# A change to a kernel

A Trainium2 kernel in Tile. Each change is traced through the code before it is run; then its result is given, and at the end why.

## The inputs

From the reference program:

~~~python
D_MODEL = 1024
BATCH = 1
SEQ = 256
DEPTH = 1
MLA_HEADS = 8
MLA_NOPE = 64
MLA_ROPE = 32
MLA_V = 64
MLA_QK = MLA_NOPE + MLA_ROPE
MLA_Q_RANK = 256
MLA_KV_RANK = 128
RET_HEADS = 4
RET_DK = 64
RET_DV = 128
CHUNK = 128
Q_BLOCK = 128
D_FF = 4 * D_MODEL
ROPE_BASE = 10000.0
EPS = 1e-5
MLA_WIDTH = MLA_HEADS * MLA_V
RET_WIDTH = RET_HEADS * RET_DV
MIX_WIDTH = MLA_WIDTH + RET_WIDTH
ALPHA = (2.0 * DEPTH) ** 0.25
BETA = (8.0 * DEPTH) ** -0.25
IN_SPLITS = (MLA_Q_RANK, MLA_KV_RANK, MLA_ROPE,
             RET_HEADS * RET_DK, RET_HEADS * RET_DK, RET_WIDTH, RET_WIDTH)
IN_WIDTH = sum(IN_SPLITS)
IN_OFFSETS = tuple(int(v) for v in np.cumsum(IN_SPLITS)[:-1])
N_META = 16
DN_HEADS = 4
DN_HEAD_DIM = 128
DN_WIDTH = DN_HEADS * DN_HEAD_DIM
DN_CONV = 4
DN_CHUNK = 64
SB_HEADS = 8
SB_HEAD_DIM = 64
SB_WIDTH = SB_HEADS * SB_HEAD_DIM
SB_BLOCK = 128
N_BRANCH = 2
IN_COLS = 4 * DN_WIDTH + 2 * DN_HEADS + 3 * SB_WIDTH + N_BRANCH * D_MODEL
COL_DN_V0 = 2 * DN_WIDTH
def setup_inputs(seed=0):
    out = dict(first_inputs(seed))
    for name, value in second_inputs(seed + 1).items():
        if name != "x":
            out[name + "_2"] = value
    return out
def setup_inputs(seed=0):
    import zlib
    import numpy as np
    out = dict(_drawn_inputs(seed))
    spreads = {}
    factors = {'b_ada': 5.507,
     'mla_q_norm': 8.0,
     'w_uq': 5.159,
     'mla_kv_norm': 8.0,
     'ret_gn_g': 8.0,
     'ret_gn_b': 33.669,
     'ln2_b': 2.765,
     'meta_tokens_2': 4.302,
     'b_gate_2': 8.0,
     'dn_a_log_2': 4.862,
     'dn_norm_g_2': 8.0,
     'ln1_b_2': 2.687,
     'router_group_b_2': 28.537,
     'router_expert_b_2': 32.023,
     'ln2_b_2': 2.852}
    for name, (base, spread) in spreads.items():
        noise = np.random.default_rng([zlib.crc32(name.encode()), seed]).standard_normal(out[name].shape)
        drawn = base * np.exp(spread * noise) if base else spread * noise
        out[name] = __import__('jax').numpy.asarray(drawn.astype(out[name].dtype))
    for name, factor in factors.items():
        out[name] = (out[name] * factor).astype(out[name].dtype)
    return out
~~~

## The kernel

This version passes the check below. Parts that the changes do not touch are left out, as marked.

~~~python
import math
from functools import partial
from itertools import chain, cycle
from contextlib import ExitStack, nullcontext
import numpy as np
import concourse.bass as bass
from concourse import mybir
F32 = mybir.dt.float32
F32R = mybir.dt.float32r
I32 = mybir.dt.int32
AF = mybir.ActivationFunctionType
ALU = mybir.AluOpType
AX = mybir.AxisListType
P = 128
D = 1024
KD = D // P
T = 256
META = 16
TM = T + META
NH = 8
DFF = 4096
# ... lines 22 to 28 stand in the diff
RMS_EPS = 1e-6
ALPHA = 2.0 ** 0.25
NEG = -1e30
# ... lines 32 to 42 stand in the diff
CONSTS = {}
def _pack(parts, table):
    off, out = 0, []
    for name, a in parts:
        table[name] = (off, a.shape[1])
        off += a.shape[1]
        out.append(a)
    return np.ascontiguousarray(np.concatenate(out, axis=1))
def shape_constants():
# ... lines 52 to 100 left out
    first = [
# ... lines 102 to 109 left out
    third = [
        ("strict", (r < c).astype(f)),
        ("before4", np.tile(before(4), (P, 1))), ("before8", np.tile(before(8), (P, 1))),
        ("iota", np.tile(np.arange(1, CAP + 1, dtype=f), (P, 1))),
        ("tie", np.tile(-np.arange(NR, dtype=f), (P, 1))), ("tiec", -i[:, None].astype(f)),
        ("number", (i[:, None] + STATIC).astype(f)),
    ]
    second += [(f"lev{n}", m) for n, m in enumerate(levels)]
    return eye, _pack(first, CONSTS), _pack(second, CONSTS), _pack(third, CONSTS), hm
def layout(inp):
# ... lines 120 to 138 left out
    out["cols"] = _pack(parts, COLS)
    rows = [a["ln_in_g"], a["ln_in_b"], a["ln1_g"][0], a["ln1_b"][0], a["ln2_g"][0], a["ln2_b"][0],
            a["ln_emb_g_2"], a["ln_emb_b_2"], a["ln1_g_2"][0], a["ln1_b_2"][0], a["ln2_g_2"][0], a["ln2_b_2"][0]]
    out["rows"] = np.ascontiguousarray(np.stack(rows))
# ... lines 143 to 145 left out
    for n, v in enumerate((b_ada[2], b_ada[5])):
        brow[n, 0] = v[:512]
        brow[n, 64] = v[512:]
    for i, v in enumerate((b_ada[3], b_ada[4])):
# ... lines 150 to 152 left out
    def slabs(w, kc, n):
        r, c = w.shape[0] // (kc * P), w.shape[1] // n
# ... lines 155 to 187 left out
    gu = np.concatenate([a["expert_w_gate_2"][0].reshape(NE, D, FE), a["expert_w_up_2"][0].reshape(NE, D, FE)], axis=2)
    out["w_gu"] = slabs(gu.reshape(NE * D, 2 * FE), 4, 2 * FE).reshape(NE, 2, P, 2048)
    w = a["expert_w_down_2"][0].reshape(NE, 2, P, 2, 512).transpose(0, 2, 3, 1, 4)
    out["w_down"] = np.ascontiguousarray(w.reshape(NE, P, 2048))
    out["ident"], out["const1"], out["const2"], out["const3"], out["headmask"] = shape_constants()
    return out
class Core:
    def __init__(self, tc, es, ap, out, probe=None):
        self.tc, self.nc, self.ap, self.out = tc, tc.nc, ap, out
# ... lines 197 to 202 stand in the diff
        self.kp = self.pool(es, "keep")
    def pool(self, es, name, side=None):
        return es.enter_context(self.tc.tile_pool(name=name, bufs=1, side=side, reuse_waits="tile"))
    def psum(self, **streams):
        self.streams = {n: cycle(b) for n, b in streams.items()}
    def ps(self, name, ring="D"):
        self.n += 1
        return self.pp.tile([P, 512], F32, tag=f"bank{next(self.streams[ring])}", name=f"{name}_{self.n}", bufs=1)
    def work(self, shape, name, ring=None, dt=F32):
        self.n += 1
        if ring is None:
            ring = min(r for r in self.rings if isinstance(r, int) and r >= 4 * math.prod(shape))
        sp, rings = (self.sp, self.rings) if ring in self.rings else self.lasting
        return sp.tile([P] + list(shape), dt, tag=f"ring{ring}", name=f"{name}_{self.n}", bufs=rings[ring])
    def keep(self, shape, name, bufs, dt=F32):
        self.n += 1
        return self.kp.tile([P] + list(shape), dt, tag=name, name=f"{name}_{self.n}", bufs=bufs)
    def small(self, n=8, dt=F32):
        self.n += 1
        return self.sm.tile([P, n], dt, tag=f"s{n}", name=f"s{n}_{self.n}", bufs=24 if n <= 8 else 64 // n)
    def col(self, name, i=0, n=1):
        o, _ = COLS[name]
        return self.cols[:, o + i:o + i + n]
    def const(self, name):
        o, n = CONSTS[name]
        return self.cst[:, o:o + n]
    def load_consts(self, name):
        n = self.ap[name].shape[1]
# ... lines 231 to 235 left out
    def load(self, src, kc, n):
        t = self.raw(kc * n)
        self.nc.sync.dma_start(t, src)
# ... lines 239 to 244 left out
    def piece(self, parts, t, i, size, pool):
# ... lines 246 to 249 left out
        wp, bufs = (self.wx, 1) if self.wx and self.cuts % (SPLITS + 1) == 0 else (self.wp, SPLITS)
        h, l = (wp.tile([P, 1024], F32R, tag=x, name=f"{x}_{self.n}", bufs=bufs) for x in ("hi", "lo"))
# ... lines 252 to 254 left out
        parts.append((h, l))
    def pieces(self, parts, n):
        def get(k, cols):
            at = k * n + cols.start
            h, l = parts[at // 1024]
            o = at % 1024
            c = slice(o, o + cols.stop - cols.start)
            return h[:, c], l[:, c]
        return get
    def slab(self, src, kc, n):
        return self.split(self.load(src, kc, n), kc, n)
    def mm3(self, out, sh, sl, mh, ml, first, last):
        mm = self.nc.tensor.matmul
        mm(out, sh, mh, start=first, stop=False)
# ... lines 269 to 278 stand in the diff
        nc.vector.tensor_scalar(v[:, :n], var, eps, None, op0=ALU.add)
        r = self.small()
        nc.gpsimd.tensor_tensor(r[:, :n], v[:, :n], self.mhalf[:, :n], op=ALU.pow)
        return r[:, :n]
    def stats(self, src, rows=P, out=None):
        nc = self.nc
        self.n += 1
        st = self.sm.tile([P, 2, 6], F32, tag="bn", name=f"bn_{self.n}", bufs=4)
        for i in range(2):
            nc.vector.bn_stats(st[:rows, i, :], src[:rows, i * 512:(i + 1) * 512])
        s = self.small()
        nc.vector.bn_aggr(s[:rows, 0:2], st[:rows])
        nc.vector.tensor_scalar(s[:rows, 2:3], s[:rows, 1:2], EPS, None, op0=ALU.add)
        r = s[:rows, 3:4] if out is None else out
        nc.gpsimd.tensor_tensor(r, s[:rows, 2:3], self.mhalf[:rows, 0:1], op=ALU.pow)
        return s[:rows, 0:1], r
    def norm(self, out, src, rows=P, scalar=False):
        nc = self.nc
        mean, r = self.stats(src, rows)
        if scalar:
            b = self.small()[:rows, 0:1]
            nc.vector.scalar_tensor_tensor(b, mean, -1.0, r, op0=ALU.mult, op1=ALU.mult)
            nc.scalar.activation(out[:rows], src[:rows], AF.Identity, bias=b, scale=r)
        else:
            nc.vector.tensor_scalar(out[:rows], src[:rows], mean, r, op0=ALU.subtract, op1=ALU.mult)
    def spread(self, out, src, nm):
        nc = self.nc
        v, sq = self.small(), self.work([D], "sq", 2048, dt=mybir.dt.bfloat16)
        nc.scalar.activation(sq, src, AF.Square, bias=nm, accum_out=v[:, 0:1])
        nc.vector.tensor_scalar(v[:, 1:2], v[:, 0:1], 1.0 / D, EPS, op0=ALU.mult, op1=ALU.add)
        return nc.gpsimd.tensor_tensor(out, v[:, 1:2], self.mhalf[:, 0:1], op=ALU.pow).ins
    def norm_affine(self, out, src, g, b):
        nc = self.nc
        mean, r = self.stats(src)
        nc.vector.scalar_tensor_tensor(out, src, mean, g, op0=ALU.subtract, op1=ALU.mult)
        nc.vector.scalar_tensor_tensor(out, out, r, b, op0=ALU.mult, op1=ALU.add)
    def row(self, i, name, ring=None):
        t = self.work([D], name, ring)
        self.nc.sync.dma_start(t, self.ap["rows"][i:i + 1, :].to_broadcast([P, D]))
        return t
    def setup(self):
        nc, ap = self.nc, self.ap
        self.xin = [self.work([D], "x") for t in range(2)]
        self.cols = self.cp.tile([P, ap["cols"].shape[1]], F32, name="cols")
        nc.sync.dma_start(self.cols, ap["cols"])
# ... lines 324 to 326 left out
        self.ident = self.cp.tile([P, P], F32, name="ident")
        nc.scalar.dma_start(self.ident, ap["ident"])
# ... lines 329 to 338 left out
        self.xh = [self.work([D], "xh", "xh") for t in range(2)]
        for t in range(2):
            self.norm(self.xh[t], self.xin[t])
# ... lines 342 to 348 left out
    def masks(self):
        self.nc.scalar.copy(self.identr, self.ident)
        self.nc.scalar.copy(self.amask, self.const("amask"))
# ... lines 352 to 364 left out
    def angles(self):
# ... lines 366 to 371 left out
        inv, ph = self.const("inv"), self.const("phase")
# ... lines 373 to 389 left out
    def split_act(self, hi, lo, f):
        self.nc.vector.tensor_copy(hi, f)
        return self.nc.vector.tensor_tensor(lo, f, hi.bitcast(F32), op=ALU.subtract).ins
# ... lines 393 to 399 left out
    def proj_in(self):
        nc, ap = self.nc, self.ap
        acc = [self.ps("acc", "acc") for _ in range(6)]
        self.hT = [self.keep([KD, TM], f"hT{s}", 1, dt=F32R) for s in "hl"]
        hh, hl = self.hT
        def modulated(k):
# ... lines 406 to 412 left out
            rows = self.work([256], "adarow")
            copied = nc.scalar.copy(rows, pa[:, :256]).ins
            for j in range(2):
                self.mm(pa[:, 256 + j:257 + j], rows[:, j * P:(j + 1) * P], self.sel4)
# ... lines 417 to 422 left out
            px = self.ps("xT")
            for t in range(2):
                self.transpose(px[:, t * P:(t + 1) * P], self.xh[t][:, k * P:(k + 1) * P])
# ... lines 426 to 432 left out
        for k in range(KD):
            if k < KD - 1:
                last = modulated(k + 1)
                nxt = weights(k + 1)
# ... lines 437 to 456 left out
    def first_mixers(self, qc, krp, rr, sg, res):
        nc, ap = self.nc, self.ap
        hh, hl = self.hT
# ... lines 460 to 475 left out
        sq = self.work([3, T], "sq")
        nc.scalar.activation(sq, qc[:, 0:3, :], AF.Square)
        psum = self.ps("ss", "ret")
# ... lines 479 to 522 left out
        for _ in chain(ret, ada):
            pass
        return gt1
    def mla(self, i, uq, ukv, ch, cl, kr, vt):
        nc = self.nc
        scale = 96.0 ** -0.5
# ... lines 529 to 588 left out
    def retention(self, rr, rv, sg):
# ... lines 590 to 603 left out
        for h in range(4):
            rows = slice(64 * (h % 2), 64 * (h % 2) + 64)
# ... lines 606 to 615 left out
        on = [self.work([4, P], "on", "ret") for _ in range(2)]
# ... lines 617 to 637 left out
        for i in range(2):
# ... lines 639 to 643 left out
            for j in range(2):
                h = 2 * i + j
                nc.scalar.activation(f[:, h, :], pt[:, j * T:(j + 1) * T], AF.Identity, bias=self.col("gn_b", h),
                                     scale=self.col("gn_g", h))
        nc.vector.tensor_tensor(f, f, sg, op=ALU.mult)
        self.split_act(self.mT[1][:, 0], self.mT[1][:, 1], f)
    def gate_row(self, gt, n):
# ... lines 651 to 665 left out
        rows = self.work([512], "gtrow", "ada")
        nc.vector.tensor_tensor(rows, pa, br, op=ALU.add)
        for nh in range(2):
            pg = self.ps("gtb")
            self.mm(pg, self.const("bc")[:, nh * P:(nh + 1) * P], rows)
            nc.scalar.copy(gt[:, nh * 512:(nh + 1) * 512], pg)
    def mod2(self):
# ... lines 673 to 682 left out
        rows = self.work([512], "gtrow", "ada")
        nc.vector.tensor_tensor(rows, pa, br, op=ALU.add)
        self.gain = self.row(2, "rowg")
        for i in range(2):
            pg = self.ps("gtb")
# ... lines 688 to 702 left out
    def residuals(self, row, xh, ring=None):
# ... lines 704 to 712 left out
    def out_part(self, py, mT, t, w, j, first, last, halves=(0, 1)):
# ... lines 714 to 719 left out
    def attend_out(self, gt1, res):
        nc, ap = self.nc, self.ap
        mT = [[m[:, s, k, :] for s in range(2)] for m in self.mT for k in range(4)]
        py = [[self.ps("y", "acc") for _ in range(2)] for _ in range(2)]
# ... lines 724 to 747 left out
        for _ in range(4):
# ... lines 749 to 752 left out
        for _ in gate:
# ... lines 754 to 756 left out
        self.xh = res
# ... lines 758 to 763 left out
    def feed_forward(self, gt2):
        nc, ap = self.nc, self.ap
        hh, hl = self.hT
        load = lambda i: self.load(ap["w_ff1"][i], KD, 256)
        acc = [[self.ps("ff", "acc") for _ in range(2)] for _ in range(2)]
        nf = DFF // 256
        hidden = {}
        def first(n):
# ... lines 772 to 778 left out
            sq = self.work([512], "ffs")
# ... lines 780 to 794 left out
        for i in range(nf):
            last = first(i)
            if i == 2:
                res = self.xh
# ... lines 799 to 814 left out
        def split(after=None):
# ... lines 816 to 819 left out
        hh, hl = self.hT
# ... lines 821 to 828 left out
        xh = [self.keep([D], "xh", 2) for t in range(2)]
        self.re, diag = self.rs[:, 4:6], {}
        split()
        for t in range(2):
# ... lines 833 to 842 left out
            last = self.spread(rs[:, 0:1], res[t], s[:, 2:3])
# ... lines 844 to 851 left out
        self.xh = xh
# ... lines 853 to 875 left out
        return diag, self.nc.gpsimd.tensor_tensor(diag, self.ident, r.to_broadcast([P, P]), op=ALU.mult).ins
# ... lines 877 to 884 left out
    def embed(self):
        nc, ap = self.nc, self.ap
        hh, hl = (a.bitcast(F32) for a in self.hT)
# ... lines 888 to 906 left out
    def project(self, w, out, n=slice(0, TM)):
        last = None
        for last in self.products(w, out, n):
            pass
        return last
    def products(self, w, out, n=slice(0, TM)):
        hh, hl = self.hT
# ... lines 914 to 929 left out
            pd = [self.ps("dn") for _ in range(2)]
# ... lines 931 to 994 left out
    def inverse(self, N, rows, heads, terms, ring, Y=None):
# ... lines 996 to 1035 left out
    def delta_meta(self, q):
# ... lines 1037 to 1046 left out
        sq, ss = self.work([P], "sqm"), self.small()
# ... lines 1048 to 1091 left out
    def delta_chunk(self, c, q):
# ... lines 1093 to 1104 left out
        sq, ss = self.work([4, P], "sq", "T"), self.small()
# ... lines 1106 to 1126 left out
        last = v4(pr)[:, :, P - 1]
# ... lines 1128 to 1130 left out
        nc.vector.tensor_tensor(kd, last, d, op=ALU.subtract)
# ... lines 1132 to 1151 left out
        for h in range(4):
            sq = self.work([P], "sqq", 512)
# ... lines 1154 to 1161 left out
    def delta_step(self, c, q, before):
# ... lines 1163 to 1198 left out
        sq, ms, v = self.work([4, P], "osq", "O"), self.small()[:, :4], self.small()[:, :4]
        nc.scalar.activation(sq, o, AF.Square)
        nc.vector.tensor_reduce(ms, sq, axis=AX.X, op=ALU.add)
# ... lines 1202 to 1239 left out
    def stick(self):
# ... lines 1241 to 1244 left out
        def logits(h):
            rows = slice(64 * (h % 2), 64 * (h % 2) + 64)
# ... lines 1247 to 1313 left out
        self.psum(dn="234501", D="67")
# ... lines 1315 to 1324 left out
        self.psum(dn="234", sb="501", D="67")
# ... lines 1326 to 1342 left out
        for _ in fill:
# ... lines 1344 to 1347 left out
    def gates(self, i):
        pg = self.ps("gate")
# ... lines 1350 to 1354 left out
    def branches(self):
        nc, ap = self.nc, self.ap
        src = []
# ... lines 1358 to 1386 left out
    def mix_out(self):
        nc, ap = self.nc, self.ap
        res = self.xh
        mT = self.mT
        py = [[self.ps("y", "acc") for _ in range(2)] for _ in range(2)]
# ... lines 1392 to 1398 left out
        pl = self.ps("logits", "gu")
        pl = [pl[:, 64 * t:64 * t + 36] for t in range(2)]
        def turn(t, i):
# ... lines 1402 to 1405 left out
            self.turned = nc.scalar.copy(hr[t][:, 4 * i:4 * i + 4, :], px.rearrange("p (k t) -> p k t", k=4)).ins
        def logits(t, i):
            for k in range(4 * i, 4 * i + 4):
                self.mm(pl[t], hr[t][:, k, :], self.wr[:, k, :], k == 0, k == KD - 1)
        def norm(t):
            mean, r = self.stats(res[t], out=self.rs[:, 6 + t:7 + t])
            nc.vector.tensor_scalar(res[t], res[t], mean, r, op0=ALU.subtract, op1=ALU.mult)
        between = {(1, 0, 3): [(turn, 0, 0)], (1, 1, 2): [(turn, 0, 1), (norm, 0)],
                   (1, 1, 3): [(logits, 0, 0), (logits, 0, 1), (self.choose, 0, pl[0]), (turn, 1, 0)]}
        for t in range(2):
            for nh in range(2):
                n = slice(nh * 512, (nh + 1) * 512)
                for j in range(2, 4):
                    for f, *a in between.get((t, nh, j), ()):
                        f(*a)
                    self.out_part(py[t], mT, t, ws[j - 2], j, False, j == 3, [nh])
                nc.vector.tensor_tensor(res[t][:, n], res[t][:, n], py[t][nh], op=ALU.add)
# ... lines 1423 to 1425 left out
        self.places(0)
        logits(1, 1)
        norm(1)
        return res, pl
    def router(self):
# ... lines 1431 to 1435 left out
        for i, w in enumerate((wb, self.wr)):
            nc.vector.tensor_reduce(sums[:, i, :], w.rearrange("p k n -> p n k"), axis=AX.X, op=ALU.add)
        pb = self.ps("router", "dn")
# ... lines 1439 to 1444 left out
    def route_tiles(self):
# ... lines 1446 to 1449 left out
        self.place, self.differ = two(g[:, 0:64]), g[:, 64:128]
        self.mask, self.el, self.rk = two(self.identr[:, 0:64]), self.ones[:, 0:32], f[:, 112:120]
        self.cst, self.sums = self.cst3, [self.cp.tile([P, 8], F32, name=f"sums{t}") for t in range(2)]
    def choose(self, t, pl):
# ... lines 1454 to 1456 left out
        nc.vector.scalar_tensor_tensor(lg, pl, self.rs[:, 6 + t:7 + t], self.smallrow[:, 8:44], op0=ALU.mult, op1=ALU.add)
        def rank(r, l, n):
# ... lines 1459 to 1461 left out
            tt(d, d, self.const(f"before{n}"), op=ALU.is_gt)
            red(r, m, axis=AX.X, op=ALU.add)
        rank(oh, lg[:, 0:4], 4)
        nc.vector.tensor_scalar(oh, oh, 0.0, None, op0=ALU.is_equal)
        ge = lambda a: a.rearrange("p (g e) -> p g e", g=4)
        group = oh[:, :, None].to_broadcast([P, 4, 8])
        tt(ge(self.el), ge(lg[:, 4:36]), group, op=ALU.mult)
# ... lines 1469 to 1471 left out
        return tt(ge(self.mask[:, t, :]), group, self.chosen[:, t, None, :].to_broadcast([P, 4, 8]), op=ALU.mult).ins
    def counts(self, t):
        if not t:
            self.pc = self.ps("place")
# ... lines 1476 to 1479 left out
    def places(self, t):
        self.nc.vector.scalar_tensor_tensor(self.place[:, t, :], self.pc[:, 32 * t:32 * t + 32], 1.0,
                                            self.mask[:, t, :].bitcast(F32), op0=ALU.add, op1=ALU.mult)
    def weigh(self):
# ... lines 1484 to 1507 left out
        self.pick = self.picks(self.comb, STATIC)
        nc.scalar.activation(self.small()[:, 0:1], self.comb[:, 0, 0:1], AF.Silu)
    def picks(self, comb, n):
        nc = self.nc
        w = 2 * P + 2 * n
        pick = self.work([2, 2 * P + 2 * NR], "pick", "pick", dt=F32R)[:, :, :w]
        ends = slice(0, P), slice(w - P, w)
        for t in range(2):
            nc.scalar.copy(pick[:, t, ends[1 - t]], self.ident)
            nc.scalar.activation(pick[:, t, ends[t]], self.ident, AF.Copy, scale=0.0)
        self.split_weights(pick, comb, n)
        return pick
    def split_weights(self, pick, comb, n):
        for t in range(2):
            h, l = (pick[:, t, P + n * i:P + n * i + n] for i in range(2))
            self.split_act(h, l, comb[:, t, 0:n])
    def ranking(self):
        nc = self.nc
        pm = self.ps("count")
        for t in range(2):
            self.mm(pm[:, :NE], self.onesr, self.mask[:, t, :], t == 0, t == 1)
        pc = self.ps("countc")
        for t in range(2):
            self.mm(pc[:NR, 0:2], self.mask[:, t, STATIC:], self.onesr[:, 0:2], t == 0, t == 1)
        self.key = self.work([NR], "key", 512)
        nc.vector.scalar_tensor_tensor(self.key, pm[:, STATIC:NE], float(NE), self.const("tie"), op0=ALU.mult, op1=ALU.add)
        c = self.small()
        nc.vector.tensor_copy(c[:NR, 1:2], pc[:NR, 0:1])
        nc.vector.scalar_tensor_tensor(c[:NR, 0:1], c[:NR, 1:2], float(NE), self.const("tiec")[:NR], op0=ALU.mult, op1=ALU.add)
        one = self.work([NR], "one", 512)[:NR]
        nc.vector.scalar_tensor_tensor(one, self.key[:NR], c[:NR, 0:1], self.ones[:NR, 64:64 + NR], op0=ALU.is_ge,
                                       op1=ALU.mult, accum_out=c[:NR, 2:3])
        perm = self.work([NR], "perm", 512)[:NR]
        nc.vector.tensor_scalar(perm, self.const("iota")[:NR, 0:NR], c[:NR, 2:3], None, op0=ALU.is_equal)
        self.most = self.small()
        nc.vector.tensor_reduce(self.most[:, 0:1], pm[:, :NE], axis=AX.X, op=ALU.max)
        yield
        pp = self.ps("ranked")
        self.mm(pp[0:1, 0:NR], self.const("number")[:NR], perm)
        self.mm(pp[0:1, 32:32 + NR], c[:NR, 1:2], perm)
        pt = self.ps("turned")
        for i, a in enumerate((self.place, self.comb)):
            for t in range(2):
                self.transpose(pt[:NR, (2 * i + t) * P:(2 * i + t + 1) * P], a[:, t, STATIC:])
        self.ids = self.work([NR], "ids", 512, dt=I32)
        nc.vector.tensor_copy(self.ids[0:1], pp[0:1, 0:NR])
        nc.vector.tensor_scalar(self.most[0:1, 1:2], pp[0:1, 32 + TOP:33 + TOP], float(CAP // 2), None, op0=ALU.add)
        nc.vector.tensor_tensor(self.most[0:1, 0:1], self.most[0:1, 0:1], self.most[0:1, 1:2], op=ALU.max)
        turned = self.work([4, P], "turned", 2048)[:NR]
        nc.vector.tensor_copy(turned, pt[:NR].rearrange("p (i t) -> p i t", i=4))
        yield
        pr = self.ps("ranked")
        for i in range(4):
            self.mm(pr[:, 32 * i:32 * i + NR], turned[:, i, :], perm)
        self.ranked, comb = (self.work([2, NR], n, 512) for n in ("place", "comb"))
        for i, a in enumerate((self.ranked, comb)):
            nc.vector.tensor_copy(a, pr[:, 64 * i:64 * i + 64].rearrange("p (t n) -> p t n", t=2)[:, :, 0:NR])
        self.pick2 = self.picks(comb, NR)
        yield
    def moe(self, xh, pl):
        nc, ap = self.nc, self.ap
        hh, hl = self.hm = [self.keep([2, D], f"hT{s}", 1, dt=F32R) for s in "hl"]
        low = lambda eng, t, n: eng.tensor_tensor(hl[:, t, n], xh[t][:, n], hh[:, t, n].bitcast(F32), op=ALU.subtract)
        half = [slice(nh * 512, (nh + 1) * 512) for nh in range(2)]
        nc.scalar.copy(hh[:, 0], xh[0])
        low(nc.gpsimd, 0, slice(0, D))
        with self.tc.issue_after(self.turned):
            for n in half:
                nc.scalar.copy(hh[:, 1, n], xh[1][:, n])
        last = self.choose(1, pl[1])
# ... lines 1578 to 1588 stand in the diff
        rows = []
        for n in half:
            rows.append([self.work([512], f"row{x}", 2048) for x in "gb"])
            for r, x in enumerate(rows[-1]):
                nc.sync.dma_start(x, ap["rows"][8 + r:9 + r, n].to_broadcast([P, 512]))
        def residual(nh):
            n, (g, b) = half[nh], rows[nh]
            with self.tc.issue_after(self.turned):
# ... lines 1597 to 1603 stand in the diff
        at = lambda e: (lambda: slice(e, e + 1))
        def ranked(r):
            def get():
# ... lines 1607 to 1665 stand in the diff
                return g, [self.expert_part(ap["w_down"][e], eng) for e in before], at
            d = [self.expert_slot() for e in before]
            for nh in range(2):
                n = slice(nh * 1024, (nh + 1) * 1024)
                for a, e in zip(d, before):
                    (eng or self.nc.sync).dma_start(a[:, n], ap["w_down"][e, :, n].rearrange("o p n -> p (o n)"))
            d = [a.rearrange("p (k n) -> p k n", k=4) for a in d]
        return g, d, at
    def expert_slot(self, dt=F32):
        self.slots += 1
        at = self.slots % (EXP_SLOTS + self.raw_slots + MORE_SLOTS) - EXP_SLOTS
        if 0 <= at < self.raw_slots:
            return self.raw()
        pool, n = (self.ep, EXP_SLOTS) if at < 0 else (self.ex, MORE_SLOTS)
        return pool.tile([P, 2048], dt, tag="expert", name=f"expert_{self.slots}", bufs=n)
    def expert_part(self, src, eng=None):
# ... lines 1682 to 1705 stand in the diff
                for j in range(2):
# ... lines 1707 to 1722 stand in the diff
                pt = self.ps("PT")
                self.mm(pt[:, 0:wd], pl[0][:, s], pick[:, 0, :], True, False)
                self.mm(pt[:, 0:wd], pl[1][:, s], pick[:, 1, :], False, True)
                PT = self.work([2, P], "PT", "PT", dt=F32R)
# ... lines 1727 to 1748 stand in the diff
        a = self.work([FE], "a")
        nc.scalar.activation(a, pg[:, :FE], AF.Silu)
        nc.vector.tensor_tensor(a, pg[:, FE:], a, op=ALU.mult)
        pa = self.ps("aT")
        for j in range(2):
            self.transpose(pa[:, j * P:(j + 1) * P], a[:, j * P:(j + 1) * P])
        aT = self.work([2, P], "aT")
        self.turned = nc.vector.tensor_copy(aT, pa[:, :T].rearrange("p (j s) -> p j s", j=2)).ins
        return aT
    def down(self, aT, dn, nh):
        n = len(dn)
        py = self.ps("dn")
        for j in range(2):
            for e in range(n):
                r = slice(P // n * e, P // n * (e + 1))
                self.mm(py[r, :], aT[:, j, r], dn[e][:, 2 * nh + j, :], j == 0, j == 1)
        return py
    def weighted(self, py, w):
        nc = self.nc
        yh, yl = (self.work([512], f"y{s}", dt=F32R) for s in "hl")
        nc.scalar.mul(yh, py, w[:, 0:1])
        nc.vector.scalar_tensor_tensor(yl, py, w[:, 0:1], yh.bitcast(F32), op0=ALU.mult, op1=ALU.subtract)
        return yh, yl
    def scatter(self, PT, y, nh, acc, first, last):
        yh, yl = y
        for a in (yh, yl):
            for t in range(2):
                self.mm(acc[t][nh], PT[:, 1 - t, :], a, first and a is yh, last and a is yl)
    def add_half(self, res, acc):
        def add(nh):
            n = slice(nh * 512, (nh + 1) * 512)
            for t in range(2):
                self.nc.vector.scalar_tensor_tensor(res[t][:, n], acc[t][nh], 1.0, res[t][:, n], op0=ALU.mult, op1=ALU.add,
                                                    accum_out=self.sums[t][:, nh:nh + 1])
        return add
    def overflow(self, res):
        nc, tc, ap = self.nc, self.tc, self.ap
        cnt = self.cp.tile([P, 1], I32, name="count")
        nc.vector.tensor_copy(cnt[0:1], self.most[0:1, 0:1])
        n = nc.values_load(cnt[0:1, 0:1], min_val=0, max_val=T + CAP)
# ... lines 1789 to 1795 stand in the diff
                                    op=ALU.is_ge)
            nc.vector.tensor_reduce(had[:, STATIC:], d, axis=AX.X, op=ALU.add)
            nc.vector.tensor_scalar(had[:, STATIC:], had[:, STATIC:], TOP + 0.5, float(CAP // 2), op0=ALU.is_lt, op1=ALU.mult)
            nc.vector.tensor_scalar(had[:, STATIC:], had[:, STATIC:], float(CAP // 2), None, op0=ALU.add)
            nc.vector.tensor_tensor(place, place, had[:, None, :].to_broadcast([P, 2, NE]), op=ALU.subtract)
            for r in range(-(-(T - CAP // 2) // CAP)):
                if r:
# ... lines 1803 to 1812 stand in the diff
                        nc.vector.tensor_copy(a, tmp)
            self.last_norm(res)
# ... lines 1815 to 1823 stand in the diff
            nc.scalar.activation(sq, res[t], AF.Square, bias=s[:, 2:3], accum_out=s[:, 3:4])
        for t in range(2):
            s = self.sums[t]
            nc.vector.scalar_tensor_tensor(x[:, t, :], res[t], s[:, 2:3], g, op0=ALU.add, op1=ALU.mult)
            nc.vector.tensor_scalar(s[:, 4:5], s[:, 3:4], 1.0 / D, EPS, op0=ALU.mult, op1=ALU.add)
            nc.gpsimd.tensor_tensor(s[:, 5:6], s[:, 4:5], self.mhalf[:, 0:1], op=ALU.pow)
# ... lines 1830 to 1834 left out
    def run(self):
        with ExitStack() as es:
            self.rawp, self.raw_slots = self.pool(es, "raw"), 3
            with ExitStack() as e:
                self.wp = self.pool(e, "weight")
                with ExitStack() as e1:
                    self.wx = self.pool(e1, "weight1")
                    self.rings, self.sp = RINGS_1, self.pool(e1, "work1")
                    self.psum(acc="012345", D="67")
                    self.setup()
                    parts = self.proj_in()
                    res = self.residuals(0, self.xh)
                    next(res)
                    self.psum(mla="2345", ret="01", D="67")
                    gt1 = self.first_mixers(*parts, res)
                    self.psum(acc="0167", D="2345")
                    self.streams["dn"] = self.streams["acc"]
                    gt2 = self.attend_out(gt1, self.xh)
# ... lines 1853 to 1859 left out
                self.ep = self.pool(es, "experts", "right")
                self.psum(acc="0145", D="6723")
                self.rings, self.sp = {}, None
                self.branches()
                self.psum(acc="0145", gu="3", D="672")
                xh, pl = self.mix_out()
            self.rings, self.sp = RINGS_3, self.pool(es, "work3")
            self.ex = self.pool(es, "more")
            self.moe(xh, pl)
_INS = ["x", "positions", "cols", "rows", "small", "brow", "w_ada1", "w_gate", "w_ada2", "w_in", "w_rv", "w_uq", "w_ukv", "w_out", "w_ff1", "w_ff2",
        "meta", "w_in2", "w_ba", "w_branch", "w_out2", "w_router", "w_gu", "w_down", "ident", "const1", "const2",
        "const3", "headmask"]
def kernel(**inputs):
    import concourse.bacc as bacc
# ... lines 1874 to 1880 stand in the diff
    with tile.TileContext(nc) as tc:
        with ExitStack() as es:
            Core(tc, es, ap, out).run()
    r = run_bass_kernel_spmd(nc, [{f"in_{n}": arrays[n] for n in _INS}], core_ids=[0])
    return r.results[0]["out_0"].reshape(1, T, D)
~~~

## The check

Each version is built for the chip and then run in the instruction-level simulator with its race detector on. The run must end, and the outputs must be finite and agree with the reference within bounds. A version can fail by a data race, a semaphore race, a deadlock, NaN or inf, wrong values, a read of memory that it has not written, or a refusal by the build. The simulator fills memory that was never written with NaN and refuses most reads of bytes that still belong to an earlier tile. Tile gives a tile its slot at its first write; tiles of one tag take their slots in the order in which the code first writes them, while other ready work may be reordered; a deadlock over slots is found when the kernel is built. The race detector takes semaphore waits and drains, with what follows from them, as order. Queue order serves between TensorE's matmuls and transposes, except in the row-tile case below; on another engine it does not order a compute instruction's write after an earlier compute instruction's read, whatever the distance. It also counts as data races, when nothing orders them, two engines on one PSUM bank and 32-partition quadrant, reads included; two matmuls from different row tiles of one tiling mode into one bank and quadrant; and two Pool instructions in which different Q7 cores both read or both write the same 16 partitions, the cores being counted from each operand's start partition. A wait on an engine's compute instruction covers its earlier compute instructions. Most reads of SBUF or PSUM bytes last written under another tensor's name are refused, padding included.

## Change 1, to the kernel above

~~~diff
--- before.py
+++ after.py
@@ -22,7 +22,7 @@
 NE = 32
 FE = 256
 CAP = 64
-STATIC, TOP = 8, 4
+STATIC, TOP = 6, 2
 NR = NE - STATIC
 ZW = 2 * META + 3 * P
 EPS = 1e-5
@@ -32,11 +32,10 @@
 PI = math.pi
 IN_COLS = 5640
 RINGS_1 = {8192: 2, 6688: 1, 4096: 5, 3072: 6, 2048: 5, 1024: 6, "xh": 2, "gt": 2, "trig": 1, "ada": 3, "ret": 6}
-RINGS_3 = {4096: 3, 2048: 4, 1024: 2, "P": 2, "PT": 4, "pick": 2, 512: 16}
-EXP_SLOTS, MORE_SLOTS = 11, 3
+RINGS_3 = {8192: 2, 2048: 4, 1024: 2, "P": 2, "PT": 4, "pick": 2, 512: 16}
+EXP_SLOTS, MORE_SLOTS = 11, 4
 SPLITS = 4
 FILL = 1
-GAPS = (1, 3, 5, 6, 7)
 RINGS_2 = {"T": 9, "o": 2}
 RINGS_M = {"P": 10, 6464: 1, "y": 12, "xp": 2, "O": 4, "S": 2, 512: 9, 1024: 1, 2048: 1, 4096: 3, 4352: 1, "u": 6}
 COLS = {}
@@ -197,6 +196,7 @@
         self.probe = probe or (lambda name, t: None)
         self.es = es
         self.n, self.slots, self.cuts, self.wx = 0, -1, 0, None
+        self.line = None
         self.cp = self.pool(es, "const")
         self.sm = self.pool(es, "small")
         self.pp = es.enter_context(self.tc.tile_pool(name="psum", bufs=1, space=bass.MemoryType.PSUM, reuse_waits="tile"))
@@ -269,10 +269,17 @@
         mm(out, sh, ml, start=False, stop=False)
         return mm(out, sl, mh, start=False, stop=last)
     def mm(self, out, lhsT, rhs, first=True, last=True):
-        self.nc.tensor.matmul(out, lhsT, rhs, start=first, stop=last)
+        with self.tc.issue_after(self.line) if self.line else nullcontext():
+            i = self.nc.tensor.matmul(out, lhsT, rhs, start=first, stop=last).ins
+        if self.line:
+            self.line = i
+        return i
     def transpose(self, out, src):
         n = src.partition_size()
-        self.nc.tensor.transpose(out, src, self.ident[:n, :n])
+        with self.tc.issue_after(self.line) if self.line else nullcontext():
+            i = self.nc.tensor.transpose(out, src, self.ident[:n, :n]).ins
+        if self.line:
+            self.line = i
     def rstd(self, var, eps, n=1):
         nc = self.nc
         v = self.small()
@@ -1578,11 +1585,11 @@
         self.counts(1)
         with self.tc.issue_after(last):
             low(nc.vector, 1, half[0])
-        first = []
+        passes, first = self.passes(), []
         for t in range(2):
             if t:
                 self.places(t)
-            first.append(self.select(self.place[:, t, 0:4], CAP))
+            first.append(self.select(passes[:2], t))
         with self.tc.issue_after(last):
             low(nc.vector, 1, half[1])
         acc = [[self.ps("moe", "acc") for _ in range(2)] for _ in range(2)]
@@ -1597,7 +1604,9 @@
                 for x in xh:
                     nc.vector.scalar_tensor_tensor(x[:, n], x[:, n], ALPHA, g, op0=ALU.mult, op1=ALU.mult)
                     nc.vector.scalar_tensor_tensor(x[:, n], b, ALPHA, x[:, n], op0=ALU.mult, op1=ALU.add)
-        self.experts(self.passes(), self.groups(), acc, self.add_half(xh, acc), first, self.ranking(), residual)
+        self.ordered = True
+        self.experts(passes, acc, self.add_half(xh, acc), first, self.ranking(), residual)
+        self.ordered, self.line = False, None
         self.last_norm(xh)
         self.overflow(xh)
     def passes(self):
@@ -1607,59 +1616,58 @@
                 n = self.nc.values_load(self.ids[0:1, r:r + 1], engines=[mybir.EngineType.SP], min_val=STATIC, max_val=NE - 1)
                 return bass.ds(n, 1)
             return get
-        static = [[at(e) for e in range(2 * p, 2 * p + 2)] for p in range(STATIC // 2)]
-        top = [[ranked(r) for r in range(2 * p, 2 * p + 2)] for p in range(TOP // 2)]
-        return static + top + [[ranked(r) for r in range(p, p + 4)] for p in range(TOP, NR, 4)]
-    def groups(self):
-        static = [(lambda t, e=e: self.place[:, t, e:e + 4], CAP, lambda: self.pick, STATIC, e) for e in range(0, STATIC, 4)]
-        rest = [(r, min(4, TOP - r), CAP) for r in range(0, TOP, 4)]
-        rest += [(r, min(8, NR - r), CAP // 2) for r in range(TOP, NR, 8)]
-        return static + [(lambda t, r=r, n=n: self.ranked[:, t, r:r + n], w, lambda: self.pick2, NR, r) for r, n, w in rest]
-    def experts(self, passes, groups, acc, done, first=None, ranking=None, residual=None, eng=None):
+        static = [([at(e), at(e + 1)], lambda t, e=e: self.place[:, t, e:e + 2], CAP, lambda: self.pick, STATIC, e)
+                  for e in range(0, STATIC, 2)]
+        def some(r, n):
+            return [ranked(i) for i in range(r, r + n)], lambda t: self.ranked[:, t, r:r + n], P // n, lambda: self.pick2, NR, r
+        top = [some(r, 2) for r in range(0, TOP, 2)]
+        rest = [some(r, 4) for r in range(TOP, NR, 4)]
+        return static + rest[:-1] + top + rest[-1:]
+    def experts(self, passes, acc, done, first=None, ranking=None, residual=None, eng=None):
         n = len(passes)
         x, pg, at = [], {}, {}
-        gathers = self.gathers(groups, x, first)
-        for _ in range(3):
-            next(gathers, None)
+        gathers = self.gathers(passes, x, first)
+        g = lambda: next(gathers, None)
+        for _ in range(4):
+            g()
+        r = (lambda: next(ranking, None)) if ranking else (lambda: None)
         y = {}
-        def down(p, nh):
-            return self.down(aT, dn, nh), x[p][2]
+        aT = dn = None
+        def down(p, dn):
+            for nh in range(2):
+                y[p, nh] = self.weighted(self.down(aT, dn, nh), x[p][2])
         def scatter(p, nh):
             self.scatter(x[p][1], y.pop((p, nh)), nh, acc, p == 0, p == n - 1)
         for p in range(n):
-            w, dn, at[p] = self.expert_weights(passes[p], at.get(p - 1), eng)
+            w, dn, at[p] = self.expert_weights(passes[p][0], at.get(p - 1), eng)
+            if p == 0:
+                between = {1: [g], 3: [r], 5: [self.weigh, r] if ranking else [], 7: [g, g]}
+                after = []
+            elif p == 1:
+                between = {1: [r, g], 5: [g, g], 7: [partial(residual, 0), partial(residual, 1)] if residual else []}
+                after = [g, g]
+            else:
+                between = {3: [g, g] if p % 2 else []}
+                after = [g, g] if p % 2 else [g, g, g]
+            pg[p] = self.gate_up(x[p][0], w, between)
             if p:
-                aT = self.hidden(pg.pop(p - 1))
-            g = lambda: next(gathers, None)
-            if ranking and p == 0:
-                r = lambda: next(ranking, None)
-                others = [g, g, r, self.weigh, r]
-            elif ranking and p == 1:
-                others = [g, partial(residual, 0), g, partial(residual, 1), g, g, g, g, r]
-            else:
-                others = [g] * (2 if p and p % 2 == 0 else 4)
-            if p > 1:
-                others += [partial(scatter, p - 2, nh) for nh in range(2)]
-            pg[p] = self.gate_up(x[p][0], w, others)
-            for f in others:
+                down(p - 1, dn)
+            aT = self.hidden(pg.pop(p))
+            for f in after:
                 f()
             if p:
                 for nh in range(2):
-                    y[p - 1, nh] = self.weighted(*down(p - 1, nh))
+                    scatter(p - 1, nh)
         p = n - 1
         _, dn, _ = self.expert_weights(None, at[p], eng)
-        aT = self.hidden(pg.pop(p))
-        for nh in range(2):
-            py = down(p, nh)
-            scatter(p - 1, nh)
-            y[p, nh] = self.weighted(*py)
+        down(p, dn)
         for nh in range(2):
             scatter(p, nh)
             done(nh)
     def expert_weights(self, experts, before, eng=None):
         ap, g, d, at = self.ap, None, None, None
         if experts is not None:
-            at = [f() for f in experts]
+            at = [get() for get in experts]
             g = [[self.expert_part(ap["w_gu"][e, i], eng) for e in at] for i in range(2)]
         if before is not None:
             if experts is not None:
@@ -1682,24 +1690,25 @@
         t = self.expert_slot()
         (eng or self.nc.sync).dma_start(t, src.rearrange("o p n -> p (o n)"))
         return t.rearrange("p (k n) -> p k n", k=4)
-    def select(self, place, width):
-        n = place.shape[1]
-        p = self.work([T], "P", "P", dt=F32R)[:, :n * width]
-        self.nc.vector.tensor_tensor(p.rearrange("p (e s) -> p e s", e=n),
-                                     self.const("iota")[:, None, :width].to_broadcast([P, n, width]),
-                                     place[:, :, None].to_broadcast([P, n, width]), op=ALU.is_equal)
+    def select(self, passes, t):
+        p = self.work([T], "P", "P", dt=F32R)
+        for i, (_, place, width, *_) in enumerate(passes):
+            n = P // width
+            self.nc.vector.tensor_tensor(p[:, i * P:(i + 1) * P].rearrange("p (e s) -> p e s", e=n),
+                                         self.const("iota")[:, None, :width].to_broadcast([P, n, width]),
+                                         place(t)[:, :, None].to_broadcast([P, n, width]), op=ALU.is_equal)
         return p
-    def gathers(self, groups, out, first=None):
+    def gathers(self, passes, out, first=None):
         nc = self.nc
         hh, hl = self.hm
-        places = lambda g: [self.select(g[0](t), g[1]) for t in range(2)]
-        nxt = first or places(groups[0])
-        yield
-        for q, (place, width, picked, np_, c0) in enumerate(groups):
-            pl = nxt
-            cols = pl[0].shape[1]
-            xT = [self.work([KD, P], "xT") for _ in range(cols // P)]
-            x = [[t] for t in xT]
+        groups = [passes[i:i + 2] for i in range(0, len(passes), 2)]
+        places = lambda g: [self.select(g, t) for t in range(2)]
+        for q, group in enumerate(groups):
+            pl = first if first and q == 0 else places(group)
+            yield
+            cols = P * len(group)
+            xT = self.work([KD, T], "xT")
+            x = [[xT[:, :, i * P:(i + 1) * P]] for i in range(len(group))]
             out += x
             for i in range(4):
                 px = self.ps("xT")
@@ -1707,16 +1716,15 @@
                     k = 2 * i + j
                     o = px[:, j * T:j * T + cols]
                     for t in range(2):
-                        self.mm(o, hh[:, t, k * P:(k + 1) * P], pl[t], t == 0, False)
-                        self.mm(o, hl[:, t, k * P:(k + 1) * P], pl[t], False, t == 1)
+                        self.mm(o, hh[:, t, k * P:(k + 1) * P], pl[t][:, :cols], t == 0, False)
+                        self.mm(o, hl[:, t, k * P:(k + 1) * P], pl[t][:, :cols], False, t == 1)
                     g, b = self.col("ln1_g2", k), self.col("ln1_b2", k)
-                    for s, a in enumerate(xT):
-                        if (s + j) % 2 if len(xT) == 1 else s:
-                            nc.vector.tensor_scalar(a[:, k, :], o[:, s * P:(s + 1) * P], g, b, op0=ALU.mult, op1=ALU.add)
-                        else:
-                            nc.scalar.activation(a[:, k, :], o[:, s * P:(s + 1) * P], AF.Identity, bias=b, scale=g)
+                    if j:
+                        nc.vector.tensor_scalar(xT[:, k, :cols], o, g, b, op0=ALU.mult, op1=ALU.add)
+                    else:
+                        nc.scalar.activation(xT[:, k, :cols], o, AF.Identity, bias=b, scale=g)
                 yield
-            for i in range(len(xT)):
+            for i, (_, _, width, picked, np_, c0) in enumerate(group):
                 s = slice(i * P, (i + 1) * P)
                 pick = picked()
                 wd = 2 * P + 2 * np_
@@ -1727,22 +1735,22 @@
                 nc.vector.tensor_copy(PT, pt[:, 0:2 * (P + 2 * np_)].rearrange("p (t n) -> p t n", t=2)[:, :, 0:P])
                 w = self.small()
                 for e in range(P // width):
-                    r, c = slice(width * e, width * (e + 1)), P + c0 + i * (P // width) + e
+                    r, c = slice(width * e, width * (e + 1)), P + c0 + e
                     nc.vector.tensor_copy(w[r, 1:2], pt[r, c + np_:c + np_ + 1])
                     nc.vector.tensor_tensor(w[r, 0:1], w[r, 1:2], pt[r, c:c + 1], op=ALU.add)
                 x[i] += [PT, w]
-                if i == len(xT) - 1 and q < len(groups) - 1:
-                    nxt = places(groups[q + 1])
                 yield
-    def gate_up(self, xT, gu, others):
+    def gate_up(self, xT, gu, between):
         n = len(gu[0])
         pg = self.ps("gu", "gu")
         for k in range(KD):
             for e in range(n):
                 r = slice(P // n * e, P // n * (e + 1))
-                self.mm(pg[r, :], xT[:, k, r], gu[k // 4][e][:, k % 4, :], k == 0, k == KD - 1)
-            if others and k in GAPS:
-                others.pop(0)()
+                i = self.mm(pg[r, :], xT[:, k, r], gu[k // 4][e][:, k % 4, :], k == 0, k == KD - 1)
+                if self.ordered and not self.line:
+                    self.line = i
+            for f in between.get(k, ()):
+                f()
         return pg
     def hidden(self, pg):
         nc = self.nc
@@ -1789,7 +1797,7 @@
         with tc.If(n > CAP):
             place, tmp = (self.work([2, NE], f"ov{i}") for i in range(2))
             nc.vector.tensor_copy(place, self.place)
-            d = self.work([NR, NR], "d", 4096)
+            d = self.work([NR, NR], "d", 8192)
             had = self.small(32)
             nc.vector.memset(had, float(CAP))
             nc.vector.tensor_tensor(d, self.key[:, None, :].to_broadcast([P, NR, NR]), self.key[:, :, None].to_broadcast([P, NR, NR]),
@@ -1803,10 +1811,10 @@
                     nc.vector.tensor_scalar(place, place, -float(CAP), None, op0=ALU.add)
                 with tc.For_i(0, NE // 4) as p:
                     acc = [[self.ps("ov", "acc") for _ in range(2)] for _ in range(2)]
-                    passes = [[lambda e=2 * i + j: bass.ds(4 * p + e, 1) for j in range(2)] for i in range(2)]
+                    passes = [([lambda e=2 * i + j: bass.ds(4 * p + e, 1) for j in range(2)],
+                               lambda t, e=2 * i: place[:, t, e:e + 2], CAP, lambda: self.pick, STATIC, 2 * i) for i in range(2)]
                     self.split_weights(self.pick, self.comb, STATIC)
-                    self.experts(passes, [(lambda t: place[:, t, 0:4], CAP, lambda: self.pick, STATIC, 0)], acc,
-                                 self.add_half(res, acc), eng=nc.gpsimd)
+                    self.experts(passes, acc, self.add_half(res, acc), eng=nc.gpsimd)
                     for a in (place, self.comb):
                         nc.vector.tensor_copy(tmp[:, :, :NE - 4], a[:, :, 4:])
                         nc.vector.tensor_copy(tmp[:, :, NE - 4:], a[:, :, :4])
@@ -1815,9 +1823,12 @@
     def last_norm(self, res):
         nc = self.nc
         x = self.expert_slot().rearrange("p (t n) -> p t n", t=2)
-        g, b = self.row(10, "rowg", 4096), self.row(11, "rowb", 4096)
+        gb = self.expert_slot().rearrange("p (t n) -> p t n", t=2)
+        for i in range(2):
+            nc.sync.dma_start(gb[:, i], self.ap["rows"][10 + i:11 + i, :].to_broadcast([P, D]))
+        g, b = gb[:, 0], gb[:, 1]
         halves = [slice(nh * 512, (nh + 1) * 512) for nh in range(2)]
-        sq = self.work([D], "sq", 4096)
+        sq = self.expert_slot()[:, :D]
         for t in range(2):
             s = self.sums[t]
             nc.vector.tensor_scalar(s[:, 2:3], s[:, 0:1], s[:, 1:2], -1.0 / D, op0=ALU.add, op1=ALU.mult)
@@ -1874,7 +1885,7 @@
     import concourse.tile as tile
     from concourse.bass_utils import run_bass_kernel_spmd
     arrays = layout(inputs)
-    nc = bacc.Bacc("TRN2", target_bir_lowering=False, num_devices=1)
+    nc = bacc.Bacc("TRN2", target_bir_lowering=False, num_devices=1, dynamic_dma_scratch_size=1024)
     ap = {n: nc.dram_tensor(f"in_{n}", arrays[n].shape, mybir.dt.from_np(arrays[n].dtype), kind="ExternalInput").ap()
           for n in _INS}
     out = nc.dram_tensor("out_0", (T, D), F32, kind="ExternalOutput").ap()
~~~

### Trace

1. The hunks, in order.
   - `STATIC, TOP = 6, 2`, so NR = 26.
   - Ring 4096 (3) becomes ring 8192 (2), `MORE_SLOTS` goes from 3 to 4, and `GAPS` goes.
   - `self.line` is added. `mm` and `transpose` chain TensorE instructions in code order once it is set.
   - `moe` builds `passes` first. `first` comes from the new `select(passes[:2], t)`.
   - `passes` carries place, width, pick and column per pass. `groups` goes.
   - `experts` gets a new timetable of `g`, `r`, `weigh` and `residual`.
   - `gathers` yields after `places` and uses one `[KD, T]` xT per pair.
   - `gate_up` takes a dict `between`.
   - Overflow: `d` moves to ring 8192 and passes become tuples.
   - `last_norm`: rows and `sq` move into expert slots.
   - `dynamic_dma_scratch_size=1024`.

2. Space. Rings grow by 16384 - 12288 = 4096 bytes and one expert slot adds 8192, 12288 together. `pick` widens by 2*2*2*4 = 32 bytes a tile. The scratch is now given as 1024, and the Trainium skill's SBUF page puts the descriptor scratch at 16 KiB per partition. About 15 KiB may come back, but the total cannot be formed from the printed lines. `d` is 26*26*4 = 2704 bytes and fits 8192.

3. Pass list. Static passes start at 0, 2, 4. `rest` starts at 2, 6, 10, 14, 18, 22, and 22 + 4 = 26 = NR. `top` starts at 0. The order is three static, five rest, top, last rest: 10 passes and five full pairs. Widths are 64 for n = 2 and 32 for n = 4. Columns in `pt` are `P + c0 + e`, at most 128 + 22 + 3 = 153, plus 26 = 179, below wd = 308. The indices hold.

4. Does each gather finish before its reader? One pair takes 7 calls: places, four images, two PT.
   - Before p = 0, four calls reach image 2.
   - At p = 0, k = 1 gives image 3, which writes columns 6 and 7 ahead of the k = 6 matmul. k = 7 gives PT0 and PT1.
   - At p = 1, `[r, g]` runs `ranking`'s third part first, so `self.ranked` and `pick2` exist before pair 1's `places`. Four more calls make the images for pass 2.
   - After p = 2, three calls make PT2, PT3 and the next places.
   - p = 3 makes four images, and the rhythm repeats to p = 9.
   Every `x[p]` is complete in code before its use.

5. xT slots: pair 2 is written at p = 3, when pair 0 was last read at p = 1. Pair 3 at p = 5 takes the slot of pair 1, read last at p = 3. The P ring (2) is refilled only after the previous pair's images. PT4 comes after p = 4 and PT0 was scattered at p = 1. These hold.

6. Ring 2048 has four slots. `moe` makes four tiles by `self.work([512], f"row{x}", 2048)`, g and b for both halves, written by DMA before `experts` is traced. Their only readers are `residual(0)` and `residual(1)`. The next printed request is `turned = self.work([4, P], "turned", 2048)` in `ranking`'s second part. When can `turned` get a slot? Only after a row tile is released, hence after `residual(0)` or `residual(1)` has run on VectorE.

7. What does `residual` follow? It now runs in code at p = 1, k = 7, under `with self.tc.issue_after(self.turned)`. The closure reads `self.turned` at the call. At that point the last setter is `hidden(pg.pop(0))`, called after `gate_up` of p = 0, where `self.turned = nc.vector.tensor_copy(aT, ...)`. `hidden` of p = 1 has not been traced. So both residuals are placed behind the VectorE copy of aT for pass 0.

8. What does that copy need? It reads `pa = self.ps("aT")`, filled by two transposes. The stream is the default D, `D="672"`, three banks with `bufs=1` each. The requests on D from `ranking`'s second part on are:
   - `pp` ("ranked"): some bank, say a.
   - `pt` ("turned"): bank b.
   - k = 7, first `g`: `ps("PT")` for pass 0: bank c.
   - k = 7, second `g`: `ps("PT")` for pass 1: bank a.
   - `hidden(0)`: `ps("aT")`: bank b.
   `gate_up` draws from "gu" and the accumulators from "acc", so neither shifts the cycle. `weigh` stands before the second `r`, so its left-out lines cannot shift it either.

9. When is bank b free? `pt` is read by `nc.vector.tensor_copy(turned, pt[:NR]...)`, and it is released after that. That copy writes the `turned` tile, which step 6 holds until a row tile is released. Chain: the aT transposes need bank b; bank b needs the copy into `turned`; that copy needs a ring 2048 slot; the slot needs a `residual`; a `residual` is ordered behind the aT copy; that copy needs the aT transposes. The chain closes on itself.

10. Can reordering break it? The scheduler may move ready work, but each link is a slot, data or explicit order edge. Tiles of bank b are first written in code order, so `pa` cannot pass `pt`. The four row tiles precede `turned` in ring 2048. Any 2048 tile within the left-out lines of `weigh` would only queue ahead of `turned`.

11. Does the earlier timetable have the same ring? There `turned` was written by the last gap of p = 0. The D requests after `pt` were `pa` of `hidden(0)`, on the next bank, and then one gather tile at k = 1, before `residual(0)` at k = 3. `pa` did not need `pt`'s bank, so that chain was open. The two PT tiles now between `pt` and `pa` close it.

12. The TensorE chain by `self.line` starts at the first gate_up matmul. It adds edges in code order only and is not needed for the cycle, though it puts all later matmuls behind the stuck transposes.

13. Remaining places. `last_norm` writes `gb` by DMA before reading it, and `sq` and `x` are written by engines first. In overflow, `self.line` is None and `ordered` is False, so no edge crosses the `If`. Overflow has two passes in one pair. Four calls and the k = 1 call give the images, and k = 7 gives both PT. No fault appears here.

14. Weighing. The circle over ring 2048, bank b and the `issue_after` edge exists on every schedule and is found when slots are given out at build, before any value is computed. A space refusal would need the unseen total to overflow despite the smaller scratch. The forecast is a deadlock over slots in pass 0 of the experts.

Verdict before the run: it deadlocks (chance of passing: 4 in 100).

### Result

The version deadlocked.

~~~text
DeadlockException: Deadlock detected!
Tile turned_975_6460 (needed by I-6461, InstTensorCopy from kernel.py::1564) is waiting for a slot of tag 'ring2048' of pool 'work3' (bufs=4); all of that tag's slots are held by rowb_950_6329, rowb_952_6333, rowg_949_6328, rowg_951_6332.
Tile aT_983_6489 (needed by I-6490, InstMatmult from kernel.py::280) is waiting for a slot of tag 'bank6' of pool 'psum' (bufs=1); all of that tag's slots are held by turned_973_6451.
Tile expert_24_6779 (needed by I-6780, InstDMACopy from kernel.py::1691) is waiting for a slot of tag 'expert' of pool 'experts' (bufs=11); all of that tag's slots are held by expert_10_6502, expert_18_6767, expert_19_6769, expert_20_6771, expert_21_6773, expert_22_6775, expert_23_6777, expert_6_6494, expert_7_6496, expert_8_6498, expert_9_6500.
If the tiles on a line above must be live at the same time, raise bufs= for their tag or give some of them another tag.
  line 1892, in kernel: with tile.TileContext(nc) as tc:
~~~

## Trying a fix

Step 9 found this circle: `turned_975` waits on `ring2048`, whose four slots the `rowg`/`rowb` tiles hold; `aT_983` waits on `bank6`, held by `turned_973`, which is `pt`. `expert_24` waits behind them. Ring 8192 has an idle slot for `turned` until pair 1's `xT`.

~~~diff
--- before.py
+++ after.py
@@ -1561,5 +1561,5 @@
         nc.vector.tensor_scalar(self.most[0:1, 1:2], pp[0:1, 32 + TOP:33 + TOP], float(CAP // 2), None, op0=ALU.add)
         nc.vector.tensor_tensor(self.most[0:1, 0:1], self.most[0:1, 0:1], self.most[0:1, 1:2], op=ALU.max)
-        turned = self.work([4, P], "turned", 2048)[:NR]
+        turned = self.work([4, P], "turned", 8192)[:NR]
         nc.vector.tensor_copy(turned, pt[:NR].rearrange("p (i t) -> p i t", i=4))
         yield
~~~

`turned` takes the second ring 8192 slot beside pair 0's `xT`. The third part of `ranking` reads it before pair 1's `xT` is written, so `pt`'s bank frees without a `residual`. The y tiles come after both residuals. No ring grows. The risks are a left-out request on ring 8192, a fault hidden behind this one, or the smaller DMA scratch; a pass is likelier than not. Chance of passing: 77 in 100.

The patched version passed the check.

The run confirms that moving `turned` opens the circle and that no second fault stops the check; it was not run on a chip. The patch cures the fault and gives up no part of the change. Sharing ring 8192 puts pair 1's `xT` behind the third part of `ranking`, but that `xT` already needed `self.ranked` through `select` for pass 3. Another remedy is one more buffer for ring 2048, as the message suggests; it was not run.

## Why change 1 failed

The rule comes from the message and the stated slot order: once all of a tag's slots are held, its next tile waits for a release, and a release waits for all accessors of the tile that holds the slot. An `issue_after` edge on such an accessor therefore counts as part of the wait.

In the older kernel `pa` came directly after `pt`, on the next bank, so it never needed `pt`'s bank.

On a chip. The build stops while the instructions are being ordered, so no program exists and nothing reaches a chip.

The trace in hindsight. The forecast before the change was right, and by the real cause. Step 9 decided it, resting on steps 6 to 8, and these hold. The name counters bear out step 8: two PT gathers with three names each (976 to 981), then `a` as 982, make the aT tile the fifth D request. The message settles the doubt in step 10, since the tile waiting for a `ring2048` slot is `turned_975`, and a left-out tile of `weigh` queued ahead of it would have been the one to wait. The patched version keeps the space growth of step 2 and the new timetable, and it passes, so the space doubt closes too.

To carry over. When a change moves work across a timetable of shared rings, list the bank requests between a PSUM tile and the next on its bank. Then follow that tile's evacuation to its SBUF slot and check whether the slot's holders are ordered, by `issue_after` or by data, behind the later tile.
